# A change to a kernel

A Trainium2 kernel in raw Bass. Each change is traced through the code before it is run; then its result is given, and at the end why.

## The inputs

From the reference program:

~~~python
D_MODEL = 1024
BATCH = 1
SEQ = 256
DEPTH = 1
N_HEADS_ATTN = 8
HEAD_DIM = 64
ATTN_WIDTH = N_HEADS_ATTN * HEAD_DIM
MOBA_BLOCK = 256
MOBA_TOPK = 3
Q_CHUNK = 32
ROPE_THETA = 500000.0
ROT_DIM = HEAD_DIM // 4
CONV_WIDTH = 512
CONV_K = 3
N_BRANCH = 2
IN_COLS = 3 * ATTN_WIDTH + 3 * CONV_WIDTH + N_BRANCH * D_MODEL
N_GROUPS = 4
EXPERTS_PER_GROUP = 8
N_EXPERTS = N_GROUPS * EXPERTS_PER_GROUP
TOPK_IN_GROUP = 2
D_EXPERT = 512
MOE_BLOCK = 128
N_MOD = 6
EPS = 1e-6
PLE_DIM = 256
HG_HEADS = 4
HG_DK = 128
HG_DV = 128
HG_KW = HG_HEADS * HG_DK
HG_VW = HG_HEADS * HG_DV
HG_CHUNK = 64
FOX_HEADS = 8
FOX_DH = 64
FOX_W = FOX_HEADS * FOX_DH
FOX_BLOCK = 128
D_FF = ((-(-8 * D_MODEL // 3) + 255) // 256) * 256
OFF_HG_Q = 0
OFF_HG_F = OFF_HG_Q + HG_KW
OFF_HG_I = OFF_HG_F + HG_KW
OFF_HG_G = OFF_HG_I + HG_VW
OFF_FOX_Q = OFF_HG_G + HG_VW
OFF_FOX_K = OFF_FOX_Q + FOX_W
OFF_FOX_V = OFF_FOX_K + FOX_W
OFF_FOX_F = OFF_FOX_V + FOX_W
OFF_GATE = OFF_FOX_F + FOX_HEADS
def setup_inputs(seed=0):
    out = dict(first_inputs(seed))
    for name, value in second_inputs(seed + 1).items():
        if name != "x":
            out[name + "_2"] = value
    return out
def setup_inputs(seed=0):
    import zlib
    import numpy as np
    out = dict(_drawn_inputs(seed))
    spreads = {}
    factors = {'g_norm1': 4.88,
     'g_norm2': 12.185,
     'g_q': 38.724,
     'g_k': 33.949,
     'conv_b': 37.905,
     'b_rg': 200.0,
     'b_re': 64.0,
     'norm_mix_g_2': 5.412,
     'hg_lb_logits_2': 8.0,
     'hg_onorm_g_2': 31.927,
     'fox_q_norm_g_2': 168.137,
     'fox_k_norm_g_2': 184.277,
     'norm_ffn_g_2': 23.02,
     'norm_ple_g_2': 200.0,
     'p_2': 10.075,
     'w_ple_gate_2': 21.269,
     'w_ple_proj_2': 10.056,
     'fox_f_bias_2': 7.11}
    for name, (base, spread) in spreads.items():
        noise = np.random.default_rng([zlib.crc32(name.encode()), seed]).standard_normal(out[name].shape)
        drawn = base * np.exp(spread * noise) if base else spread * noise
        out[name] = __import__('jax').numpy.asarray(drawn.astype(out[name].dtype))
    for name, factor in factors.items():
        out[name] = (out[name] * factor).astype(out[name].dtype)
    return out
~~~

## The kernel

This version passes the check below. Parts that the changes do not touch are left out, as marked.

~~~python
from contextlib import ExitStack
import concourse.bass as bass
from concourse import mybir
import numpy as np
F32 = mybir.dt.float32
I32 = mybir.dt.int32
F32R = mybir.dt.float32r
ALU = mybir.AluOpType
ACT = mybir.ActivationFunctionType
AX = mybir.AxisListType
P = 128
D = 1024
KD = D // P
T = 256
TT = T // P
HEADS = 8
DH = 64
# ... lines 18 to 20 left out
CT = CW // P
GROUPS = 4
PER_GROUP = 8
EXPERTS = GROUPS * PER_GROUP
ROUTES = GROUPS + EXPERTS
PAIRS = EXPERTS // 2
# ... lines 27 to 32 left out
HG = 4
# ... lines 34 to 36 left out
COL = 512
SLOTS = 6
SLOT = KD * COL
LEVELS = [64, 32, 16, 8, 4, 2, 1]
SC = 3 * P
C_IDENT = 0
C_ONES = C_IDENT + P
# ... lines 44 to 49 left out
C_LEVEL = C_UPTO + P
C_IOTA = C_LEVEL + len(LEVELS) * P
C_ALL = C_IOTA + CAP
PARAM_ROWS = [("c", KD), ("b_ada", 6 * KD), ("g_norm1", KD), ("conv_w", 3 * CT), ("conv_b", CT),
              ("norm_mix_g_2", KD), ("hg_lb_logits_2", 2 * HG), ("hg_onorm_g_2", 1), ("norm_ffn_g_2", KD),
              ("norm_ple_g_2", KD)]
PARAM_AT = {}
PARAM_N = 0
for _name, _rows in PARAM_ROWS:
    PARAM_AT[_name] = PARAM_N
# ... lines 60 to 76 left out
    for table, at in ((np.cos(angle), C_COS), (np.sin(angle), C_SIN)):
# ... lines 78 to 80 left out
    def __init__(self, psum, first, count, order, done, free, released, uncounted=()):
        self.psum, self.first, self.count, self.done, self.free = psum, first, count, done, free
        self.index = {name: n for n, name in enumerate(order)}
        assert len(self.index) == len(order)
        self.order, self.claimed = order, 0
        self.done_at, self.released = {}, {}
# ... lines 87 to 97 left out
    def claim(self, pe, name):
        assert self.index[name] == self.claimed, (name, self.order[self.claimed])
        self.claimed += 1
        if self.index[name] >= self.count:
            pe.wait_ge(*self.released[self.order[self.index[name] - self.count]])
        return self.bank(name)
    def ready(self, engine, name):
        engine.wait_ge(self.done, self.done_at[name])
        return self.bank(name)
# ... lines 107 to 109 left out
def two_blocks(nc, A, consts, out):
    with ExitStack() as ctx:
# ... lines 112 to 117 left out
        def sem(name):
            if name not in sems:
                sems[name] = ctx.enter_context(nc.semaphore(name))
            return sems[name]
        ps = ctx.enter_context(nc.psum_tensor("ps", [P, 8, 512], F32))
        ring = sb("ring", [P, SLOTS, SLOT])
        cst = sb("cst", [P, C_ALL])
        prow = sb("prow", [P, P])
# ... lines 126 to 128 left out
        hr = sb("hr", [P, KD, T])
# ... lines 130 to 133 left out
        ga2b = sb("ga2b", [P, D])
# ... lines 135 to 137 left out
        acc = sb("acc", [P, 2, COL])
        cpad = sb("cpad", [P, KD, 32])
        wr = sb("wr", [P, KD, ROUTES])
        wfox = sb("wfox", [P, KD, HEADS])
        br = sb("br", [P, ROUTES])
        gain = sb("gain", [P, 4, DH])
        fbias = sb("fbias", [P, HEADS])
# ... lines 145 to 150 left out
        sc_c = sb("sc_c", [P, 4, KD])
        mod = sb("mod", [P, 6 * KD])
        scale1 = sb("scale1", [P, KD])
        scale2 = sb("scale2", [P, KD])
        ffnmod = sb("ffnmod", [P, 3, KD])
# ... lines 156 to 167 left out
        twin = {name: ctx.enter_context(nc.sbuf_tensor(name + "_r", shape, F32R if dt == F32 else dt))
                for name, shape, dt in layout}
        ident = cst[:, C_IDENT:C_IDENT + P]
        ones = cst[:, C_ONES:C_ONES + P]
        causal = cst[:, C_CAUSAL:C_CAUSAL + SC]
        before = cst[:, C_BEFORE:C_BEFORE + P]
# ... lines 174 to 178 left out
        def pc(name, at=0, n=None):
# ... lines 180 to 191 left out
        ga1b = part(0, 4)
# ... lines 193 to 200 left out
        xnT = gates_flat[:, 0:KD * T].rearrange("p (k t) -> p k t", t=T)
# ... lines 202 to 205 left out
        lead_h, rest_h = twin["hl"], twin["hr"]
        wf_lead, wf_rest = (twin["wfs"][:, n, :, :] for n in range(2))
        S = part(0, 1).rearrange("p (t c) -> p t c", t=TT)
# ... lines 209 to 253 left out
        TH = [(t, h) for t in range(TT) for h in range(2)]
        UNITS1 = [f"{name}{u}" for name in ("q", "k", "v", "xb", "cg", "bg") for u in range(2)]
        UNITS1 += [f"gate{n}{t}" for n in range(4) for t in range(TT)]
# ... lines 257 to 263 stand in the diff
        dense_order += [f"ffn{m}{t}" for m in range(FFN_CHUNKS) for t in range(TT)]
        dense_order += [f"down{t}{h}" for t, h in TH] + [f"ple{c}{t}" for c, t in WO]
# ... lines 266 to 274 left out
        ATT_STEPS = HEADS + 3
# ... lines 276 to 288 stand in the diff
            if name == "xb1":
# ... lines 290 to 300 stand in the diff
        level_units = {n: [n] if n != "diag" else ["diaga", "diagb"] for n in level_names}
        LEVEL_AT = {unit: n for n, unit in enumerate(UNITS2[UNITS2.index("fv0"):][:len(level_names)])}
# ... lines 303 to 325 left out
        small_order += [f"xf{t}{h}" for t, h in TH]
        small_order += [f"at{m}" for m in range(FFN_CHUNKS - 2)] + ["ppt", f"at{FFN_CHUNKS - 2}"]
# ... lines 328 to 334 stand in the diff
            for name, ready in (("xb", "xb_ready"), ("bg", "yb_ready"), ("hf", "hf_scaled"), ("hq", "hq_scaled")):
                dense_released[f"{name}{u}"] = sem(ready), u + 1
            dense_released[f"moe{2 * u}"] = sem("x2_left"), u + 1
            dense_released[f"moe{2 * u + 1}"] = sem("x2_right"), u + 1
# ... lines 339 to 353 left out
        small_released = {"cT": (sem("c_ready"), 1), "params": (sem("pcol_ready"), 1), "rsb": (sem("rsb_ready"), 1),
                          "fox": (sem("fox_z"), TT), "ppt": (sem("pt_rest"), 1)}
        for n, (t, h) in enumerate(TH):
# ... lines 357 to 361 left out
            for i, name in enumerate(("xm", "xf", "xp")):
                small_released[f"{name}{t}{h}"] = sem("norm_rest"), TT * KD * i + 4 * n + 4
        for u in range(2):
            small_released[f"ho{u}"] = sem("ho_read"), u + 1
            small_released[f"yt{u}"] = sem("hy_rest"), u + 1
# ... lines 367 to 376 stand in the diff
            for tag in ("", "_b"):
                small_released[f"pt{tag}{h}"] = sem("pT_ready"), h + 1 + HEADS * SECOND[tag]
                small_released[f"pv{tag}{h}"] = sem("values_rest"), h + 1 + HEADS * SECOND[tag]
        for m in range(FFN_CHUNKS):
            small_released[f"at{m}"] = sem("act_rest"), m + 1
        dense = Rotation(ps, 0, 4, dense_order, sem("dense_done"), [sem(f"dense_free{b}") for b in range(4)],
                         dense_released, [f"moe{n}" for n in range(4)])
        small = Rotation(ps, 4, 4, small_order, sem("small_done"), [sem(f"small_free{b}") for b in range(4)],
                         small_released)
        GA, GB, HA, HB = (ps[:, 4 + b, :] for b in range(4))
        chunks, slot_of, arrive_at = {}, {}, {}
        landed, busy = [0] * SLOTS, [None] * SLOTS
        holds = {}
        def cols(w, at, n=COL):
            return w[:, at:at + n].rearrange("(k p) n -> p k n", p=P)
        def rows_of(w, at=0, n=None):
            return w[at:w.shape[0] if n is None else at + n, :].rearrange("(k p) n -> p k n", p=P)
        def wide(slot):
            return ring[:, slot, :].rearrange("p (k n) -> p k n", k=KD)
        def tall(slot):
            return ring[:, slot, :].rearrange("p (k n) -> p k n", n=D)
        def chunk(name, slot, loads, released):
            holds[name], busy[slot] = busy[slot], released
            chunks[name], slot_of[name] = loads, slot
            landed[slot] += 16 * len(loads)
            arrive_at[name] = landed[slot]
        def after(unit):
            return dense.done, dense.done_at[unit]
        def small_after(unit):
# ... lines 406 to 440 stand in the diff
        busy[3], busy[5] = after("pb11"), after("wo11")
        moe_holds = [busy[slot] for slot in MOE_SLOT]
        moe_in_base = []
        for slot, name in zip(MOE_SLOT, MOE_USED):
# ... lines 445 to 468 left out
        slot = ROT2[(len(split_chunks) - 15) % 3]
        chunk("pproj", slot, [(tall(slot)[:, 0:2, :], rows_of(A["w_ple_proj_2"][0]))], small_after("pp11"))
        DOWN = []
        for n in range(0, FFT, 4):
# ... lines 473 to 477 left out
            slot = ROT2[(len(split_chunks) - 15) % 3]
# ... lines 479 to 484 left out
        def fourth(row, h, j):
            return row[:, h * COL:(h + 1) * COL].rearrange("p (q j) -> p j q", j=4)[:, j, :]
        chunk_in = [sem(f"chunk_in{s}") for s in range(SLOTS)]
        spare_in = [sem(f"spare_in{s}") for s in range(SLOTS)]
        M = {name: m for m, name in enumerate(split_chunks)}
# ... lines 490 to 498 stand in the diff
        IN_ARENA = {M["wo0"]: "pv7", M["wo_b1"]: "pv_b7"}
        gates_r = flat(twin["gates"][:, :, :], "p t c -> p (t c)")
        def lead_home(m):
# ... lines 502 to 507 left out
            at = 3 if m < 14 else 1
            return at, ring_r[:, at, :]
# ... lines 510 to 516 stand in the diff
            before_ = [n for n in range(m) if lead_home(n)[0] == lead_home(m)[0]]
            n = before_[-1]
# ... lines 519 to 523 left out
        def halves(m):
            size, slot = split_size[m], slot_of[split_chunks[m]]
# ... lines 526 to 534 left out
        def lead_w(m, at, n=COL):
            return lead_home(m)[1][:, at:at + n]
        def rest_w(m, at, n=COL):
# ... lines 538 to 550 left out
        def _(sp_):
            def load(name):
                if holds[name] is not None:
                    sp_.wait_ge(*holds[name])
# ... lines 555 to 564 stand in the diff
                sp_.wait_ge(*moe_holds[n])
                expert_load(sp_, n, 0, chunk_in)
            sp_.wait_ge(sem("flag_ready"), 1)
# ... lines 568 to 585 left out
            for n, (c, t) in enumerate(WO):
                sp_.wait_ge(sem("out_ready"), n + 1)
                sp_.dma_start(out[0, t * P:(t + 1) * P, c * COL:(c + 1) * COL],
                              x[:, t, c * COL:(c + 1) * COL]).then_inc(sem("out_sent"), 16)
            sp_.wait_ge(sem("out_sent"), 64)
# ... lines 591 to 608 stand in the diff
                    pool.wait_ge(sem("w_lead"), lead_done[m + 1])
                    for a in (0, HALF_SLOT // 2):
                        b = a + HALF_SLOT // 2
                        nc.gpsimd.tensor_tensor(rest[:, a:b], w[:, a:b], lead[:, a:b].bitcast(F32),
# ... lines 613 to 618 stand in the diff
                rest_weights(m)
# ... lines 620 to 626 left out
        def _(pe):
            mm = nc.tensor.matmul
# ... lines 629 to 648 left out
            def channel_tiles(name, chunk_name, u, h_ready):
                m = M[chunk_name]
                o = dense.claim(pe, name)
                for j in range(2):
                    at = (2 * u + j) * P
# ... lines 654 to 659 left out
            def branch_rows(name, chunk_name, t, h, y_lead, y_rest):
# ... lines 661 to 666 left out
                last.then_inc(dense.done, 1)
            def transposes(name, row, h):
                o = small.claim(pe, name)
# ... lines 670 to 699 stand in the diff
                for u in range(2):
                    o = small.claim(pe, f"{name}{u}")
# ... lines 702 to 707 left out
            def scores(tag, h):
# ... lines 709 to 712 left out
                if SECOND[tag]:
                    pe.wait_ge(sem("fox_c_ready"), 1)
                    first, second = (fz[:, 0, t * HEADS + h:t * HEADS + h + 1].to_broadcast([P, P]) for t in range(TT))
                    for n, (t, s) in enumerate(((0, 0), (1, 0), (1, 1))):
                        into = o[:, n * P:(n + 1) * P]
# ... lines 718 to 765 left out
            pe.wait_ge(sem("first_in"), 16)
# ... lines 767 to 789 stand in the diff
                    channel_tiles(name, chunk_name, u, h1_ready)
# ... lines 791 to 794 left out
                if name == "xb1":
# ... lines 796 to 805 stand in the diff
                for k in range(KD):
# ... lines 807 to 810 left out
                last.then_inc(dense.done, 1)
# ... lines 812 to 835 stand in the diff
            pe.wait_ge(sem("route_in"), 96)
# ... lines 837 to 1099 left out
                    norm_transposes("xp", x4_ready, TH[2:4])
                token_rows(f"ple{c}{t}", f"ple{c}", t, lambda t, k: (sem("norm_rest"), 2 * TT * KD + KD * t + k + 1))
# ... lines 1102 to 1114 stand in the diff
                    af(sp[:, h % 4, a:b], sp[:, h % 4, a:b], ACT.Exp, bias=aneg[:, h, t:t + 1], scale=SCALE,
# ... lines 1116 to 1151 left out
            def norm_leads(name, gain_name, units):
                for t, h in units:
                    src = small.ready(act_, f"{name}{t}{h}")
                    for j in range(4):
                        k = 4 * h + j
                        af(lead_h[:, k, t * P:(t + 1) * P], src[:, j * P:(j + 1) * P], ACT.Identity,
                           scale=pc(gain_name, k, 1)).then_inc(sem("norm_lead"), 1)
            def merged_leads(tag, t):
                for h in range(2):
# ... lines 1161 to 1208 stand in the diff
                    lead_weights(M[name] + 1)
# ... lines 1210 to 1213 left out
                elif name.startswith("gate"):
                    n = int(name[4])
                    src = dense.ready(act_, unit)
                    af(gates[:, u, n * COL:(n + 1) * COL], src, ACT.Tanh, scale=0.5).then_inc(sem("gates_ready"), 1)
                if unit in ("v1", "xb1"):
                    which, dst = ("tq", qT) if unit == "v1" else ("tk", kT)
                    for i in range(2):
# ... lines 1221 to 1244 stand in the diff
                copy_out(x1T[:, t, h * COL:(h + 1) * COL], small, f"x1t{t}{h}", "x1T_ready")
            def x1_permuted(t, h):
                af(xp[:, t, 4 * h:4 * h + 4, :], x[:, t, h * COL:(h + 1) * COL].rearrange("p (q j) -> p j q", j=4),
                   ACT.Copy).then_inc(sem("xp_ready"), 1)
# ... lines 1249 to 1285 left out
            act_.wait_ge(sem("fox_in"), 32)
# ... lines 1287 to 1418 left out
        def _(dve):
            v = nc.vector
            chain = [0]
            def link(ins):
                chain[0] += 1
                ins.then_inc(sem("dve_chain"), 1)
                dve.wait_ge(sem("dve_chain"), chain[0])
# ... lines 1426 to 1499 left out
            def rest_weights(m):
                w, rest, lead = halves(m)[0]
                dve.wait_ge(sem("w_lead"), lead_done[m] + 1)
                v.tensor_tensor(rest, w, lead.bitcast(F32), ALU.subtract).then_inc(sem("w_rest_a"), 1)
            def gated_a(tag, t, h):
                src = dense.ready(dve, f"pa{tag}{t}{h}")
                dve.wait_ge(sem("gates_ready"), TT * h + t + 1 + 8 * SECOND[tag])
                g = gates[:, t, h * COL:(h + 1) * COL]
                v.scalar_tensor_tensor(g, g, 1.0, src, ALU.add, ALU.mult).then_inc(sem("pa_done"), 1)
# ... lines 1509 to 1538 left out
            v.tensor_copy(cpad[:, :, 0], sc_c[:, 3, :]).then_inc(sem("cpad_ready"), 1)
# ... lines 1540 to 1544 left out
            dve.wait_ge(sem("x_in"), 16)
# ... lines 1546 to 1550 left out
            link(v.tensor_tensor(lbt[:, 7, :], lbt[:, 2, :], lbt[:, 6, :], ALU.mult))
# ... lines 1552 to 1604 stand in the diff
                    dve.wait_ge(sem("xb_ready"), u + 1)
# ... lines 1606 to 1619 left out
                if n in (6, 7):
                    u = n - 6
                    dve.wait_ge(sem("yb_lead"), u + 1)
                    v.tensor_tensor(two_tiles(yb_r, u), two_tiles(ybT, u), two_tiles(yb_l, u).bitcast(F32),
# ... lines 1624 to 1633 stand in the diff
            v.scalar_tensor_tensor(scale2[:, :], mod[:, 4 * KD:5 * KD], 1.0, ffnmod[:, 2, :], ALU.add,
                                   ALU.mult).then_inc(sem("scale2_ready"), 1)
            dve.wait_ge(sem("scale2_ready"), 1)
            dve.wait_ge(sem("route_in"), 96)
            small.ready(dve, "pv7")
            for k in range(KD):
                v.tensor_scalar(wrs[:, k, :], wr[:, k, :], scale2[:, k:k + 1], None, ALU.mult).then_inc(sem("wrs_ready"), 1)
            rest_weights(M["pb"])
            for t, h in TH:
                gated_a("", t, h)
            rest_weights(M["wo0"])
            for t, h in TH[0:3]:
                gated_b("", t, h)
            merged_rests("", 0)
# ... lines 1648 to 1650 left out
            dve.wait_ge(sem("ga_ready"), 2)
            wo_tmp = sp_flat[:, COL:2 * COL]
            for n, (c, t) in enumerate(WO):
# ... lines 1654 to 1658 left out
                into = x[:, t, c * COL:(c + 1) * COL]
# ... lines 1660 to 1662 left out
                    release(v.tensor_tensor(brx, src[:, 0:ROUTES], br[:, :], ALU.add), small, "rb")
# ... lines 1664 to 1726 left out
            dve.wait_ge(sem("ga_ready"), 4)
# ... lines 1728 to 1742 left out
                    dve.wait_ge(sem("moe_w3_used"), i + done + 1)
# ... lines 1744 to 2002 left out
~~~

## The check

Each version is built for the chip and then run in the instruction-level simulator with its race detector on. The run must end, and the outputs must be finite and agree with the reference within bounds. A version can fail by a data race, a semaphore race, a deadlock, NaN or inf, wrong values, a read of memory that it has not written, or a refusal by the build. The simulator fills memory that was never written with NaN and refuses most reads of bytes that still belong to an earlier tile. The race detector takes semaphore waits and drains, with what follows from them, as order. Queue order serves between TensorE's matmuls and transposes, except in the row-tile case below; on another engine it does not order a compute instruction's write after an earlier compute instruction's read, whatever the distance. It also counts as data races, when nothing orders them, two engines on one PSUM bank and 32-partition quadrant, reads included; two matmuls from different row tiles of one tiling mode into one bank and quadrant; and two Pool instructions in which different Q7 cores both read or both write the same 16 partitions, the cores being counted from each operand's start partition. A wait on an engine's compute instruction covers its earlier compute instructions. Most reads of SBUF or PSUM bytes last written under another tensor's name are refused, padding included.

## Change 1, to the kernel above

~~~diff
--- before.py
+++ after.py
@@ -257,7 +257,7 @@
         UNITS2 = [f"{name}{u}" for name in ("fq", "hf", "hq", "fk", "fv", "hi", "hg") for u in range(2)]
         UNITS2 += [f"gate_b{n}{t}" for n in range(4) for t in range(TT)]
         FFN_CHUNKS = DFF // (COL // 2)
-        dense_order = UNITS1 + [f"pa{t}{h}" for t, h in TH] + [f"pb{t}{h}" for t, h in TH]
+        dense_order = ["g1"] + UNITS1 + [f"pa{t}{h}" for t, h in TH] + [f"pb{t}{h}" for t, h in TH]
         dense_order += [f"wo{c}{t}" for c, t in WO] + [f"moe{n}" for n in range(4)]
         dense_order += UNITS2 + [f"pa_b{t}{h}" for t, h in TH] + [f"pb_b{t}{h}" for t, h in TH]
         dense_order += [f"wo_b{c}{t}" for c, t in WO]
@@ -276,13 +276,12 @@
         att1 = [attention_names(n, "") for n in range(ATT_STEPS)]
         att2 = [attention_names(n, "_b") for n in range(ATT_STEPS)]
         ATT1_AT = {unit: n for n, unit in enumerate(UNITS1[UNITS1.index("cg0"):][:ATT_STEPS])}
-        ADA_AT = {"cg0": 6, "bg0": 7, "gate10": 8, "gate20": 9, "gate30": 4}
-        ARAW_AT = {"gate21": 4, "gate31": 5}
-        ADA_ORDER = [0, 1, 2, 3, 6, 7, 8, 9, 4, 5, 10, 11]
-        ADA_PE = (0, 1, 2, 3, 4, 5, 10, 11)
+        PAIR_AT = {"q1": ("g2", 0), "k1": ("g2", 1), "v1": ("g2", 2), "xb1": ("g2", 3)}
+        PAIR_AT.update({f"gate{n}0": ("g3", n) for n in range(4)})
+        ROW_AT = {"cg0": 4, "cg1": 5, "bg0": 10, "bg1": 11}
+        ADA_GROUPS = {"g1": (0, 1, 2, 3), "g2": (10, 11, 4, 5), "g3": (6, 7, 8, 9)}
         ADA_ROWS = (4, 5, 10, 11)
-        small_order = ["cT", "params", "araw0", "araw1", "ada0"] + [f"xt{t}{h}" for t, h in TH]
-        small_order += ["araw2", "ada1", "araw3", "ada2", "ada3"]
+        small_order = ["cT", "params"] + [f"xt{t}{h}" for t, h in TH] + ["cols_g1"]
         for name in UNITS1:
             if name == "v1":
                 small_order += ["tq0", "tq1"]
@@ -290,11 +289,11 @@
                 small_order += ["tk0", "tk1"]
             if name in ATT1_AT:
                 small_order += att1[ATT1_AT[name]]
-            if name in ADA_AT:
-                small_order.append(f"ada{ADA_AT[name]}")
-            if name in ARAW_AT:
-                small_order.append(f"araw{ARAW_AT[name]}")
-        small_order += ["ada5", "araw10", "ada10", "mt00", "mt01", "araw11", "mt10", "mt11", "ada11", "x1t00", "x1t01", "rb",
+            if name in ROW_AT:
+                small_order.append(f"ada{ROW_AT[name]}")
+            if name in PAIR_AT:
+                small_order.append("%s_%d" % PAIR_AT[name])
+        small_order += ["cols_g3", "mt00", "mt01", "mt10", "mt11", "x1t00", "x1t01", "rb",
                         "x1t10", "lgt0", "x1t11", "lgt1", "rank"]
         n_block1 = len(small_order)
         level_names = ["cross"] + [f"lev{m}" for m in LEVELS] + ["diag"]
@@ -328,7 +327,7 @@
         small_order += [f"pp{t}{h}" for t, h in TH] + [f"at{FFN_CHUNKS - 1}"] + [f"xp{t}{h}" for t, h in TH]
         def rows_ready(name, u):
             return sem(f"{name[-1]}_rows"), u + 1 + 2 * (name[0] == "f")
-        dense_released = {}
+        dense_released = {"g1": (sem("acc_copied"), 1)}
         for u in range(2):
             for name in ("q", "k", "v", "fq", "fk", "fv", "hi"):
                 dense_released[f"{name}{u}"] = rows_ready(name, u)
@@ -367,10 +366,12 @@
             for tag in ("", "_b"):
                 small_released[f"tq{tag}{u}"] = sem("qT_ready"), u + 1 + 2 * SECOND[tag]
                 small_released[f"tk{tag}{u}"] = sem("kT_ready"), u + 1 + 2 * SECOND[tag]
-        for n, c in enumerate(ADA_PE):
-            small_released[f"araw{c}"] = sem("acc_act"), n + 1
-        for n, c in enumerate(c for c in ADA_ORDER if c not in ADA_ROWS):
-            small_released[f"ada{c}"] = sem("mod_raw"), n + 1
+        for n, group in enumerate(("g2", "g3")):
+            small_released[f"{group}_0"] = sem("acc_copied"), n + 2
+            for m in range(1, 4):
+                small_released[f"{group}_{m}"] = sem("acc_added"), 3 * n + m
+        for n, group in enumerate(("g1", "g3")):
+            small_released[f"cols_{group}"] = sem("mod_raw"), n + 1
         for n, c in enumerate(ADA_ROWS):
             small_released[f"ada{c}"] = sem("ga_ready"), n + 1
         for h in range(HEADS):
@@ -406,35 +407,51 @@
             return small.done, small.done_at[unit]
         w_ada, w_in, w_in2 = A["w_ada"][0], A["w_in"][0], A["w_in_2"][0]
         split_chunks, last_unit, split_size = [], [], []
-        def ada(c, slot):
-            if c in ADA_PE:
-                released = small_after(f"araw{c}")
-            else:
-                released = sem("acc_dve"), 1 + [a for a in ADA_ORDER if a not in ADA_PE].index(c)
-            chunk(f"ada{c}", slot, [(wide(slot), cols(w_ada, c * COL))], released)
+        pairs_loaded = [0]
+        def ada(group, n, slot):
+            loads, at = [], 0
+            for c, size in ((0, 4),) if group == "g1" else ((10, 2), (4, 2)) if group == "g2" else ((6, 4),):
+                src = w_ada[2 * n * P:2 * (n + 1) * P, c * COL:(c + size) * COL].rearrange("(k p) n -> p k n", p=P)
+                loads.append((pair_of(slot)[:, :, at:at + size * COL], src))
+                at += size * COL
+            pairs_loaded[0] += 1
+            chunk(f"{group}_{n}", slot, loads, (sem("ada_pairs"), pairs_loaded[0]))
+        def pair_of(slot):
+            return ring[:, slot, :].rearrange("p (k n) -> p k n", k=2)
         def weights(name, slot, loads, unit, size=SLOT):
             split_chunks.append(name)
             last_unit.append(unit)
             split_size.append(size)
             chunk(name, slot, loads, after(unit))
         IN1 = dict(q=0, k=1, v=2, xb=3, bg=4, cg=5, gate0=6, gate1=7, gate2=8, gate3=9)
-        for c, slot in ((0, 4), (1, 3), (2, 5)):
-            ada(c, slot)
         ROT1 = (1, 2, 0)
-        LATE = {"q": (3,), "v": (6,), "bg": (7,), "gate0": (8,), "gate2": (9,)}
-        for n, name in enumerate(("q", "k", "v", "xb", "cg", "bg", "gate0", "gate1", "gate2", "gate3")):
-            slot = ROT1[n % 3]
+        ROT_NAMES = ("q", "k", "v", "xb", "cg", "bg", "gate0", "gate1", "gate2", "gate3")
+        def columns_in(name):
+            slot = ROT1[ROT_NAMES.index(name) % 3]
             weights(name, slot, [(wide(slot), cols(w_in, IN1[name] * COL))], name + "1")
-            for c in LATE.get(name, ()):
-                ada(c, 0 if c == 3 else 4)
-        ada(4, 4)
+        ada("g1", 0, 5)
+        ada("g1", 1, 3)
+        columns_in("q")
+        ada("g1", 2, 4)
+        ada("g1", 3, 0)
+        columns_in("k")
+        columns_in("v")
+        ada("g2", 0, 4)
+        for n, name in enumerate(("xb", "cg", "bg")):
+            columns_in(name)
+            ada("g2", n + 1, 4)
+        columns_in("gate0")
+        ada("g3", 0, 4)
+        columns_in("gate1")
+        columns_in("gate2")
+        ada("g3", 1, 4)
+        columns_in("gate3")
         weights("pa", 2, [(tall(2), rows_of(A["w_pa"][0]))], "pa11")
+        ada("g3", 2, 4)
         weights("pb", 0, [(tall(0), rows_of(A["w_pb"][0]))], "pb11")
-        ada(5, 4)
+        ada("g3", 3, 4)
         weights("wo0", 1, [(wide(1), cols(A["w_o"][0], 0))], "wo01")
-        ada(10, 4)
         weights("wo1", 2, [(wide(2), cols(A["w_o"][0], COL))], "wo11")
-        ada(11, 4)
         loads1 = list(chunks)
         MOE_SLOT = (4, 3, 0, 5, 1, 2)
         MOE_USED = ("w1_used", "w1_used", "w3_used", "w3_used", "ys1_done", "ys1_done")
@@ -490,9 +507,8 @@
         def arrived(engine, name):
             engine.wait_ge(chunk_in[slot_of[name]], arrive_at[name])
             return slot_of[name]
-        acc_n = {c: n for n, c in enumerate(ADA_ORDER)}
-        def ada_acc(c):
-            return acc[:, acc_n[c] % 2, :]
+        def ada_acc(group):
+            return acc[:, int(group == "g2"), :]
         ring_r = twin["ring"]
         arena_r = twin["arena"]
         HALF_SLOT = SLOT // 2
@@ -510,7 +526,7 @@
         def lead_holds(m):
             if m in IN_ARENA:
                 return small_after(IN_ARENA[m])
-            first = {0: small_after("araw2"), 1: small_after("araw1"), 14: (sem("moe_w3_used"), PAIRS),
+            first = {0: (sem("ada_pairs"), 1), 1: (sem("ada_pairs"), 2), 14: (sem("moe_w3_used"), PAIRS),
                      15: (sem("moe_ys1_done"), PAIRS), M["ple1"]: (sem("down_chunks"), 4)}
             if m in first:
                 return first[m]
@@ -555,10 +571,10 @@
                 for view, src in chunks[name]:
                     sp_.dma_start(view, src).then_inc(chunk_in[slot_of[name]], 16)
             sp_.dma_start(cst[:, 0:C_FIRST], consts[:, 0:C_FIRST]).then_inc(sem("first_in"), 16)
-            load("ada0")
-            sp_.dma_start(x[:, :, :], A["x"][0].rearrange("(t p) d -> p t d", p=P)).then_inc(sem("x_in"), 16)
-            for name in loads1[1:]:
+            for name in loads1:
                 load(name)
+                if name == "g1_1":
+                    sp_.dma_start(x[:, :, :], A["x"][0].rearrange("(t p) d -> p t d", p=P)).then_inc(sem("x_in"), 16)
                 if name == "k":
                     sp_.dma_start(cst[:, C_FIRST:], consts[:, C_FIRST:]).then_inc(sem("cst_in"), 16)
             for n in (1, 2, 0, 4, 3, 5):
@@ -591,18 +607,19 @@
         @block.gpsimd
         def _(pool):
             nc.gpsimd.memset(uT[:, :, 0:2], 0.0).then_inc(sem("pad_ready"), 1)
-            pool.dma_start(br[:, 0:GROUPS], A["b_rg"].to_broadcast([P, GROUPS])).then_inc(sem("route_in"), 16)
-            pool.dma_start(br[:, GROUPS:], A["b_re"].to_broadcast([P, EXPERTS])).then_inc(sem("route_in"), 16)
-            for h in range(2):
-                rows = slice(h * COL, (h + 1) * COL)
-                for name, at, n in (("w_rg", 0, GROUPS), ("w_re", GROUPS, EXPERTS)):
-                    pool.dma_start(wr[:, 4 * h:4 * h + 4, at:at + n],
-                                   A[name][0, rows].rearrange("(p j) n -> p j n", p=P)).then_inc(sem("route_in"), 16)
-            for n, src in enumerate((A["b_ada"][0, 3 * D:4 * D], A["b_ada"][0, 4 * D:5 * D], A["g_norm2"][0, :])):
-                pool.dma_start(ffnmod[:, n, :].rearrange("p (h j) -> p h j", h=2),
-                               src.rearrange("(h p j) -> p h j", p=P, j=4)).then_inc(sem("ffnmod_in"), 16)
-            pool.dma_start(wfox[:, :, :], cols(w_in2, 3584, HEADS)).then_inc(sem("fox_in"), 16)
-            pool.dma_start(fbias[:, :], A["fox_f_bias_2"].to_broadcast([P, HEADS])).then_inc(sem("fox_in"), 16)
+            def small_loads():
+                pool.dma_start(br[:, 0:GROUPS], A["b_rg"].to_broadcast([P, GROUPS])).then_inc(sem("route_in"), 16)
+                pool.dma_start(br[:, GROUPS:], A["b_re"].to_broadcast([P, EXPERTS])).then_inc(sem("route_in"), 16)
+                for h in range(2):
+                    rows = slice(h * COL, (h + 1) * COL)
+                    for name, at, n in (("w_rg", 0, GROUPS), ("w_re", GROUPS, EXPERTS)):
+                        pool.dma_start(wr[:, 4 * h:4 * h + 4, at:at + n],
+                                       A[name][0, rows].rearrange("(p j) n -> p j n", p=P)).then_inc(sem("route_in"), 16)
+                for n, src in enumerate((A["b_ada"][0, 3 * D:4 * D], A["b_ada"][0, 4 * D:5 * D], A["g_norm2"][0, :])):
+                    pool.dma_start(ffnmod[:, n, :].rearrange("p (h j) -> p h j", h=2),
+                                   src.rearrange("(h p j) -> p h j", p=P, j=4)).then_inc(sem("ffnmod_in"), 16)
+                pool.dma_start(wfox[:, :, :], cols(w_in2, 3584, HEADS)).then_inc(sem("fox_in"), 16)
+                pool.dma_start(fbias[:, :], A["fox_f_bias_2"].to_broadcast([P, HEADS])).then_inc(sem("fox_in"), 16)
             def rest_weights(m):
                 if len(halves(m)) == 2:
                     w, rest, lead = halves(m)[1]
@@ -613,6 +630,8 @@
                                                 ALU.subtract).then_inc(sem("w_rest_b"), 1)
             for m in range(M["fq"]):
                 rest_weights(m)
+                if m == M["v"]:
+                    small_loads()
             dense.ready(pool, "pb11")
             nc.gpsimd.memset(scT, 0.0).then_inc(sem("scores_zeroed"), 1)
             for m in range(M["fq"], M["pproj"]):
@@ -670,30 +689,35 @@
                 for j in range(4):
                     last = nc.tensor.transpose(o[:, j * P:(j + 1) * P], row[:, h * COL + j * P:h * COL + (j + 1) * P], ident)
                 last.then_inc(small.done, 1)
-            def modulation_sums(c):
-                arrived(pe, f"ada{c}")
-                w = wide(slot_of[f"ada{c}"])
-                o = small.claim(pe, f"araw{c}")
-                for k in range(KD):
-                    j = k % 4
-                    last = mm(o[32 * j:32 * j + 32, :], lhsT=cpad[:, k, :], rhs=w[:, k, :], start=k < 4, stop=k >= 4)
+            def modulation_pair(group, n, o, start, stop):
+                arrived(pe, f"{group}_{n}")
+                w = pair_of(slot_of[f"{group}_{n}"])
+                for k in range(2):
+                    for i in range(4):
+                        last = mm(o[32 * i:32 * i + 32, :], lhsT=cpad[:, 2 * n + k, :], rhs=w[:, k, i * COL:(i + 1) * COL],
+                                  start=start and k == 0, stop=stop and k == 1)
+                last.then_inc(sem("ada_pairs"), 1)
+            def late_pair(group, n):
+                o = small.claim(pe, f"{group}_{n}")
+                modulation_pair(group, n, o, True, True)
+                nc.tensor.nop().then_inc(small.done, 1)
+            def modulation_row(c):
+                o = small.claim(pe, f"ada{c}")
+                pe.wait_ge(sem("acc_added"), 3)
+                at = 32 * ADA_GROUPS["g2"].index(c)
+                for j in range(COL // P):
+                    r = PARAM_AT["b_ada"] + c * (COL // P) + j
+                    mm(o[:, j * P:(j + 1) * P], lhsT=ident[:, at:at + 1].to_broadcast([P, P]),
+                       rhs=ada_acc("g2")[:, j * P:(j + 1) * P], start=True, stop=False)
+                    last = mm(o[:, j * P:(j + 1) * P], lhsT=ident[0:PARAM_N, r:r + 1].to_broadcast([PARAM_N, P]),
+                              rhs=prow[0:PARAM_N, :], start=False, stop=True)
                 last.then_inc(small.done, 1)
-            def modulation(c):
-                o = small.claim(pe, f"ada{c}")
-                if c in ADA_PE:
-                    pe.wait_ge(sem("acc_act"), ADA_PE.index(c) + 1)
-                else:
-                    pe.wait_ge(sem("acc_dve"), c - 5)
-                if c in ADA_ROWS:
-                    for j in range(COL // P):
-                        r = PARAM_AT["b_ada"] + c * (COL // P) + j
-                        mm(o[:, j * P:(j + 1) * P], lhsT=ones, rhs=ada_acc(c)[:, j * P:(j + 1) * P], start=True, stop=False)
-                        last = mm(o[:, j * P:(j + 1) * P], lhsT=ident[0:PARAM_N, r:r + 1].to_broadcast([PARAM_N, P]),
-                                  rhs=prow[0:PARAM_N, :], start=False, stop=True)
-                else:
-                    for j in range(COL // P):
-                        columns = ada_acc(c)[:, j * P:(j + 1) * P] if c < 6 else fourth(ada_acc(c), 0, j)
-                        last = mm(o[:, j:j + 1], lhsT=columns, rhs=ones[:, 0:1], start=True, stop=True)
+            def modulation_columns(group):
+                o = small.claim(pe, f"cols_{group}")
+                pe.wait_ge(*((sem("acc_copied"), 1) if group == "g1" else (sem("acc_added"), 6)))
+                for j in range(COL // P):
+                    columns = ada_acc(group)[:, j * P:(j + 1) * P] if group == "g1" else fourth(ada_acc(group), 0, j)
+                    last = mm(o[:, 4 * j:4 * j + 4], lhsT=columns, rhs=ident[:, 0:P:32], start=True, stop=True)
                 last.then_inc(small.done, 1)
             def head_transposes(name, row, ready, count):
                 pe.wait_ge(sem(ready), count)
@@ -767,23 +791,22 @@
             pe.wait_ge(sem("c_in"), 16)
             o = small.claim(pe, "cT")
             nc.tensor.transpose(o[:, 0:KD], prow[0:KD, :], ident[0:KD, 0:KD]).then_inc(small.done, 1)
+            pe.wait_ge(sem("cpad_ready"), 1)
+            g1 = dense.claim(pe, "g1")
+            modulation_pair("g1", 0, g1, True, False)
+            modulation_pair("g1", 1, g1, False, False)
             pe.wait_ge(sem("params_in"), 16 * (len(PARAM_ROWS) - 1))
             o = small.claim(pe, "params")
             nc.tensor.transpose(o[:, 0:PARAM_N], prow[0:PARAM_N, :], ident[0:PARAM_N, 0:PARAM_N]).then_inc(small.done, 1)
-            pe.wait_ge(sem("cpad_ready"), 1)
-            modulation_sums(0)
-            modulation_sums(1)
-            modulation(0)
             for t, h in TH:
                 pe.wait_ge(sem("xn_ready"), t + 1)
                 transposes(f"xt{t}{h}", xn[:, t, :], h)
-            modulation_sums(2)
-            modulation(1)
-            modulation_sums(3)
-            modulation(2)
-            modulation(3)
+            modulation_pair("g1", 2, g1, False, False)
+            modulation_pair("g1", 3, g1, False, True)
+            nc.tensor.nop().then_inc(dense.done, 1)
+            modulation_columns("g1")
             def h1_ready(t, k):
-                return sem("h1_rest"), k + 1
+                return sem("h1_rest"), KD * t + k + 1
             for name in UNITS1:
                 chunk_name, u = name[:-1], int(name[-1])
                 if chunk_name in ("xb", "cg", "bg"):
@@ -796,10 +819,10 @@
                     head_transposes("tk", krow, "k_normed", 1)
                 if name in ATT1_AT:
                     attention_step("", att1[ATT1_AT[name]])
-                if name in ADA_AT:
-                    modulation(ADA_AT[name])
-                if name in ARAW_AT:
-                    modulation_sums(ARAW_AT[name])
+                if name in ROW_AT:
+                    modulation_row(ROW_AT[name])
+                if name in PAIR_AT:
+                    late_pair(*PAIR_AT[name])
             def out_rows(tag, c, t):
                 m = M[f"wo{tag}{c}"]
                 o = dense.claim(pe, f"wo{tag}{c}{t}")
@@ -812,24 +835,18 @@
             pe.wait_ge(sem("values_rest"), HEADS)
             for t, h in TH:
                 branch_rows(f"pa{t}{h}", "pa", t, h, ya_l, ya_r)
-                if (t, h) == (0, 0):
-                    modulation(5)
-                if (t, h) == (1, 0):
-                    modulation_sums(10)
             pe.wait_ge(sem("yb_rest"), 2)
             for t, h in TH:
                 if (t, h) == (1, 1):
                     merged_transposes("", 0)
                 branch_rows(f"pb{t}{h}", "pb", t, h, yb_l, yb_r)
                 if (t, h) == (0, 0):
-                    modulation(10)
+                    modulation_columns("g3")
             def x1_ready(t, h):
                 return sem("x1_ready"), 2 * t + h + 1
             out_rows("", 0, 0)
-            modulation_sums(11)
             merged_transposes("", 1)
             out_rows("", 1, 0)
-            modulation(11)
             out_rows("", 0, 1)
             route_transposes(TH[0:2])
             o = small.claim(pe, "rb")
@@ -1102,13 +1119,11 @@
         @block.scalar
         def _(act_):
             af = nc.scalar.activation
-            for name, n in PARAM_ROWS:
-                a = A[name]
+            def param_load(name):
+                a, at = A[name], PARAM_AT[name]
                 rows = {2: "a (k p) -> (a k) p", 3: "a b (k p) -> (a b k) p"}[len(a.shape)]
-                act_.dma_start(prow[PARAM_AT[name]:PARAM_AT[name] + n, :],
+                act_.dma_start(prow[at:at + dict(PARAM_ROWS)[name], :],
                                a.rearrange(rows, p=P)).then_inc(sem("c_in" if name == "c" else "params_in"), 16)
-            for n, name in enumerate(("g_q", "g_k", "fox_q_norm_g_2", "fox_k_norm_g_2")):
-                act_.dma_start(gain[:, n, :], A[name].to_broadcast([P, DH])).then_inc(sem("gain_in"), 16)
             def exps(tag, h):
                 act_.wait_ge(sem("max_ready"), h + 1 + HEADS * SECOND[tag])
                 for t, (a, b) in enumerate(((0, P), (P, SC))):
@@ -1161,48 +1176,50 @@
                     src = small.ready(act_, f"mt{tag}{t}{h}")
                     af(lead_h[:, 4 * h:4 * h + 4, t * P:(t + 1) * P], src.rearrange("p (k t) -> p k t", t=P),
                        ACT.Copy).then_inc(sem("merged_lead"), 1)
+            param_load("c")
             src = small.ready(act_, "cT")
             af(sc_c[:, 0, :], src[:, 0:KD], ACT.Copy).then_inc(sem("c_ready"), 1)
             act_.wait_ge(sem("c_ready"), 1)
             af(sc_c[:, 1, :], sc_c[:, 0, :], ACT.Tanh, scale=0.5).then_inc(sem("tanh_c_ready"), 1)
+            for name, _ in PARAM_ROWS[1:]:
+                param_load(name)
+            for n, name in enumerate(("g_q", "g_k", "fox_q_norm_g_2", "fox_k_norm_g_2")):
+                act_.dma_start(gain[:, n, :], A[name].to_broadcast([P, DH])).then_inc(sem("gain_in"), 16)
             src = small.ready(act_, "params")
             af(pcol[:, :], src[:, 0:PARAM_N], ACT.Copy).then_inc(sem("pcol_ready"), 1)
             for t, h in TH:
                 square(t, h, 0, lambda t, h: (sem("x_in"), 16))
             act_.wait_ge(sem("lb_sub_ready"), 1)
             af(lbt[:, 2:4, :], lbt[:, 0:2, :], ACT.Exp).then_inc(sem("lb_exp_ready"), 1)
-            def modulation_acc(c):
-                src = small.ready(act_, f"araw{c}")
-                n = acc_n[c]
-                if n >= 2:
-                    small.ready(act_, f"ada{ADA_ORDER[n - 2]}")
-                af(ada_acc(c), src, ACT.Copy).then_inc(sem("acc_act"), 1)
-            def modulation_out(c):
-                src = small.ready(act_, f"ada{c}")
-                if c in ADA_ROWS:
-                    half = c % 2
-                    into = (ga1b if c < 6 else ga2b)[:, half * COL:(half + 1) * COL]
-                    af(into, src, ACT.Identity, scale=0.5 if c < 6 else 1.0).then_inc(sem("ga_ready"), 1)
-                else:
-                    n = COL // P
-                    af(mod[:, c * n:(c + 1) * n], src[:, 0:n], ACT.Copy).then_inc(sem("mod_raw"), 1)
-            modulation_acc(0)
-            modulation_acc(1)
-            modulation_out(0)
             for t, h in TH:
                 src = small.ready(act_, f"xt{t}{h}")
                 af(xnT[:, 4 * h:4 * h + 4, t * P:(t + 1) * P], src.rearrange("p (k t) -> p k t", t=P),
                    ACT.Copy).then_inc(sem("xnT_ready"), 1)
-            modulation_acc(2)
-            modulation_out(1)
             lead_weights(0)
-            modulation_acc(3)
-            modulation_out(2)
-            modulation_out(3)
+            def modulation_sums(group):
+                if group == "g1":
+                    src = dense.ready(act_, "g1")
+                else:
+                    src = small.ready(act_, f"{group}_0")
+                if group == "g3":
+                    small.ready(act_, "cols_g1")
+                af(ada_acc(group), src, ACT.Copy).then_inc(sem("acc_copied"), 1)
+            def modulation_columns(group):
+                src = small.ready(act_, f"cols_{group}")
+                c = ADA_GROUPS[group][0]
+                af(mod[:, 4 * c:4 * c + 16].rearrange("p (c j) -> p c j", c=4),
+                   src[:, 0:16].rearrange("p (j c) -> p c j", c=4), ACT.Copy).then_inc(sem("mod_raw"), 1)
+            def modulation_row(c):
+                src = small.ready(act_, f"ada{c}")
+                into = (ga1b if c < 6 else ga2b)[:, (c % 2) * COL:(c % 2 + 1) * COL]
+                af(into, src, ACT.Identity, scale=0.5 if c < 6 else 1.0).then_inc(sem("ga_ready"), 1)
+            modulation_sums("g1")
+            modulation_columns("g1")
             act_.wait_ge(sem("scale1_ready"), 1)
-            for k in range(KD):
-                af(lead_h[:, k, :], xnT[:, k, :], ACT.Identity, bias=mod[:, k:k + 1],
-                   scale=scale1[:, k:k + 1]).then_inc(sem("h1_lead"), 1)
+            for t in range(TT):
+                for k in range(KD):
+                    af(lead_h[:, k, t * P:(t + 1) * P], xnT[:, k, t * P:(t + 1) * P], ACT.Identity, bias=mod[:, k:k + 1],
+                       scale=scale1[:, k:k + 1]).then_inc(sem("h1_lead"), 1)
             for unit in UNITS1:
                 name, u = unit[:-1], int(unit[-1])
                 if u == 0:
@@ -1221,24 +1238,20 @@
                         copy_out(two_tiles(dst, i), small, f"{which}{i}", f"{which[1]}T_ready")
                 if unit in ATT1_AT:
                     attention_step("", att1[ATT1_AT[unit]], ya_l)
-                if unit in ADA_AT:
-                    modulation_out(ADA_AT[unit])
-                if unit in ARAW_AT:
-                    modulation_acc(ARAW_AT[unit])
+                if unit in ROW_AT:
+                    modulation_row(ROW_AT[unit])
+                if unit in PAIR_AT and PAIR_AT[unit][1] == 0:
+                    modulation_sums(PAIR_AT[unit][0])
                 if unit == "gate00":
                     for n in range(2):
                         act_.wait_ge(sem("yb_ready"), n + 1)
                         af(two_tiles(yb_l, n), two_tiles(ybT, n), ACT.Copy).then_inc(sem("yb_lead"), 1)
             lead_weights(M["pb"])
-            modulation_out(5)
             lead_weights(M["wo0"])
-            modulation_acc(10)
-            modulation_out(10)
+            modulation_columns("g3")
             lead_weights(M["wo1"])
             merged_leads("", 0)
-            modulation_acc(11)
             merged_leads("", 1)
-            modulation_out(11)
             def x1_ready(t, h):
                 return sem("x1_ready"), 2 * t + h + 1
             def x1_columns(t, h):
@@ -1552,53 +1565,50 @@
             link(v.tensor_scalar(lbt[:, 4, :], lbt[:, 7, :], -1.0, 1.0, ALU.mult, ALU.add))
             link(v.tensor_scalar(oghalf[:, :], pc("hg_onorm_g_2"), 0.5, None, ALU.mult))
             rest_weights(0)
-            def modulation(c, half):
-                into, w = ada_acc(c), wide(slot_of[f"ada{c}"])
-                if half == 0:
-                    arrived(dve, f"ada{c}")
-                    small.ready(dve, f"ada{ADA_ORDER[acc_n[c] - 2]}")
-                    link(v.tensor_scalar(into, w[:, 0, :], sc_c[:, 3, 0:1], None, ALU.mult))
-                for k in range(1, 4) if half == 0 else range(4, KD):
-                    last = v.scalar_tensor_tensor(into, w[:, k, :], sc_c[:, 3, k:k + 1], into, ALU.mult, ALU.add)
-                    if k < KD - 1:
-                        link(last)
-                if half == 1:
-                    last.then_inc(sem("acc_dve"), 1)
-            dve.wait_ge(sem("mod_raw"), 4)
+            def modulation_sums(group, n):
+                src = small.ready(dve, f"{group}_{n}")
+                before_ = 3 * (group == "g3") + n - 1
+                dve.wait_ge(*((sem("acc_added"), before_) if n > 1 else (sem("acc_copied"), 2 + (group == "g3"))))
+                v.tensor_tensor(ada_acc(group), src, ada_acc(group), ALU.add).then_inc(sem("acc_added"), 1)
+            dve.wait_ge(sem("mod_raw"), 1)
             link(v.tensor_tensor(mod[:, 0:2 * KD], mod[:, 0:2 * KD], pc("b_ada", 0, 2 * KD), ALU.add))
             link(v.scalar_tensor_tensor(scale1[:, :], mod[:, KD:2 * KD], 1.0, pc("g_norm1"), ALU.add, ALU.mult))
             v.tensor_copy(rs[:, 9, :], rs[:, 0, :]).then_inc(sem("scale1_ready"), 1)
             dve.wait_ge(sem("xnT_ready"), 4)
-            for n in range(KD + 2):
-                if n < KD:
-                    v.tensor_scalar(hr[:, n, :], xnT[:, n, :], scale1[:, n:n + 1], mod[:, n:n + 1], ALU.mult,
-                                    ALU.add).then_inc(sem("h1_full"), 1)
-                if n >= 2:
-                    k = n - 2
-                    dve.wait_ge(sem("h1_full"), k + 1)
-                    dve.wait_ge(sem("h1_lead"), k + 1)
-                    v.tensor_tensor(rest_h[:, k, :], hr[:, k, :], lead_h[:, k, :].bitcast(F32),
-                                    ALU.subtract).then_inc(sem("h1_rest"), 1)
+            for t in range(TT):
+                rows = slice(t * P, (t + 1) * P)
+                for n in range(KD + 2):
+                    if n < KD:
+                        v.tensor_scalar(hr[:, n, rows], xnT[:, n, rows], scale1[:, n:n + 1], mod[:, n:n + 1], ALU.mult,
+                                        ALU.add).then_inc(sem("h1_full"), 1)
+                    if n >= 2:
+                        k = n - 2
+                        dve.wait_ge(sem("h1_full"), KD * t + k + 1)
+                        dve.wait_ge(sem("h1_lead"), KD * t + k + 1)
+                        v.tensor_tensor(rest_h[:, k, rows], hr[:, k, rows], lead_h[:, k, rows].bitcast(F32),
+                                        ALU.subtract).then_inc(sem("h1_rest"), 1)
             rest_weights(M["k"])
             rest_weights(M["v"])
+            modulation_sums("g2", 1)
             dve.wait_ge(sem("gain_in"), 64)
             dve.wait_ge(sem("cst_in"), 16)
             dve.wait_ge(sem("q_rows"), 2)
             head_norm(qrow, 0, True, "q_normed")
             rest_weights(M["xb"])
+            modulation_sums("g2", 2)
             dve.wait_ge(sem("k_rows"), 2)
             head_norm(krow, 1, True, "k_normed")
             rest_weights(M["cg"])
-            modulation(6, 0)
-            modulation(6, 1)
+            modulation_sums("g2", 3)
             dve.wait_ge(sem("pad_ready"), 1)
             def conv(c):
                 w = lambda tap: pc("conv_w", tap * CT + c, 1)
                 link(v.tensor_scalar(xbT[:, c, :], uT[:, c, 0:T], w(0), pc("conv_b", c, 1), ALU.mult, ALU.add))
                 for tap in (1, 2):
                     link(v.scalar_tensor_tensor(xbT[:, c, :], uT[:, c, tap:tap + T], w(tap), xbT[:, c, :], ALU.mult, ALU.add))
-            ADA_STEPS = {0: (7, 0), 2: (7, 1), 3: (8, 0), 4: (8, 1), 6: (9, 0), 7: (9, 1)}
             for n in range(HEADS + 4):
+                if n in (7, 9, 11):
+                    modulation_sums("g3", (n - 5) // 2)
                 if n in (1, 2):
                     u = n - 1
                     src = dense.ready(dve, f"cg{u}")
@@ -1624,10 +1634,8 @@
                                     ALU.subtract).then_inc(sem("yb_rest"), 1)
                 if n in (0, 2, 4, 6, 8):
                     rest_weights(M["bg"] + n // 2)
-                if n in ADA_STEPS:
-                    modulation(*ADA_STEPS[n])
             rest_weights(M["pa"])
-            dve.wait_ge(sem("mod_raw"), 8)
+            dve.wait_ge(sem("mod_raw"), 2)
             dve.wait_ge(sem("ffnmod_in"), 48)
             link(v.tensor_tensor(mod[:, 3 * KD:5 * KD], mod[:, 3 * KD:5 * KD], ffnmod[:, 0:2, :].rearrange("p a k -> p (a k)"),
                                  ALU.add))
~~~

### Trace

1. The hunks, in order.
- `dense_order` gains "g1" at index 0, so every dense bank moves by one.
- The ADA tables become `PAIR_AT`, `ROW_AT`, `ADA_GROUPS`; `small_order` is rewritten.
- Releases: `g1` on `acc_copied`, pairs on `acc_copied`/`acc_added`, `cols_*` on `mod_raw`.
- `ada()` loads row pairs of `w_ada` into slots 5, 3, 4, 0, then 4, released by `ada_pairs`; `acc` is indexed by group.
- `lead_holds` 0 and 1 move to `ada_pairs`.
- SP moves the `x` load after `g1_1`; Pool moves its small loads after `rest_weights(M["v"])`.
- PE gets `modulation_pair`, `late_pair`, `modulation_row`, `modulation_columns`; `h1_ready` counts by token tile.
- ACT loads `c` first and copies sums, columns and rows.
- DVE adds pairs, splits `hr`/`rest_h` by tile, and waits `mod_raw` 1 and 2 instead of 4 and 8.

2. Ring slots. `ada` numbers the pairs 1 to 12: g1 1-4, g2 5-8, g3 9-12. PE runs them in that order: four g1, then q1, k1, v1, xb1, then gate00, gate10, gate20, gate30. Slot 4 holds g1_2 (3), then g2_0 waits 3, g2_1 waits 5, g2_2 6, g2_3 7, g3_0 8, g3_1 9, g3_2 10, g3_3 11. Slot 0: g1_3, then `v` waits 4. Does SP's single queue block? `load("pa")` waits gate11 before g3_2 loads, and PE needs g3_2 only after gate20. `load("pb")` waits gate21 before g3_3, needed after gate30. No cycle among the loads.

3. Values of a pair. The output `o[32 * i:32 * i + 32, :]` is column tile i, one quadrant each, K=128, M=32, N=512 fp32, one bank. For g1, start is set only at n=0, k=0 in each quadrant and stop at n=3, k=1. The Trainium skill's PSUM page makes the clear per bank and quadrant, so the four groups do not clear one another. If column 0 of `cpad` carries the signal, row 32i holds chunk i. `rhs=ident[:, 0:P:32]` then gives `o[m, 4j+i] = acc[32i, 128j+m]`, and ACT's `"p (j c) -> p c j"` lands it at `mod[:, 4c+j]`: columns 0-15 for g1, 24-39 for g3. `ident[:, at:at+1]` broadcast picks row 0, 32, 64 or 96 for chunks 10, 11, 4, 5, matching the two loads of g2. Right.

4. Accumulator order. acc[0] is written by g1, read by `cols_g1`, then rewritten by g3 only after `small.ready(act_, "cols_g1")`. DVE adds wait `acc_copied` 2 or 3, then `acc_added` 1, 2 and 4, 5. PE rows wait 3 and columns 6. Bank releases agree: g3_1 gives 3*1+1 = 4. Closed.

5. Completion by nop. `nc.tensor.nop().then_inc(small.done, 1)` follows the matmuls, and ACT or DVE then reads that bank. The Trainium skill's PSUM page says an increment on a trailing nop may fire while a matmul is in flight. Does the check object? Its stated rule is that a wait on an engine's compute instruction covers its earlier compute instructions, which would cover a nop on PE's stream. This is a chip hazard and a possible, not certain, report here. It stays open.

6. Small claim order. PE claims cT, params, xt00..xt11, cols_g1; then g2_0 at q1, g2_1 at k1, tq0, tq1, g2_2, tk0, tk1, g2_3, the attention names with ada4/5/10/11, and g3_n. That matches `small_order`. After the units, `cols_g3` precedes mt00 in the list; PE claims it after pb00 and mt00 before pb11. The assertion in `claim` holds.

7. Early start. PE now waits `cpad_ready` before the params transpose. DVE's lines before `cpad` are partly left out; the printed `sc_c` chain needs only cT and Tanh. No cycle is visible there.

8. The h1 tiles. DVE and ACT both count KD*t + k + 1: first 1, middle 9 (t=1, k=0), last 16. q0 waits 1-8, q1 waits 9-16. Later channel tiles follow q1 on PE, so all 16 are met. Closed.

9. DVE during attention. `modulation_sums("g3", 1)` runs at n=7 and waits for the pair after gate10 (step 6). The rests for gate1 and gate2 come at n=4 and 6, before n=7 and n=9; gate3 comes at n=8, before n=11 waits on gate30. Those printed waits form no loop.

10. The second `mod_raw` wait. Who supplies value 2? ACT's only two sources are `modulation_columns("g1")` and `modulation_columns("g3")`. The second reads `small.ready(act_, "cols_g3")`, so PE must have run `modulation_columns("g3")`. On PE that stands in the pb loop:
`branch_rows(f"pb{t}{h}", ...)` then `if (t, h) == (0, 0): modulation_columns("g3")`.
So pb00 must be issued first.

11. What does pb00 need? The dense order has pa00, pa01, pa10, pa11, pb00 consecutively, and the dense rotation has 4 banks. Adding "g1" shifts every index by one and keeps that distance of 4. `claim` does `pe.wait_ge(*self.released[self.order[self.index[name] - self.count]])`, so pb00's bank is pa00's, free once pa00 has been read. The printed reader of pa00 is `gated_a`: `dense.ready(dve, f"pa{tag}{t}{h}")`, ending in `.then_inc(sem("pa_done"), 1)`, on DVE. The exact release entry is among lines left out, but a valid release must follow that read. The body of `branch_rows` is left out too; pb's first weight half comes from DVE's `rest_weights(M["pb"])`, a second reason for the same wait.

12. Where is DVE then? Its order after the loop is `rest_weights(M["pa"])`, `dve.wait_ge(sem("mod_raw"), 2)`, `ffnmod_in`, the scale2 work, wrs, `rest_weights(M["pb"])`, then `for t, h in TH: gated_a("", t, h)`. Both `gated_a` and the pb rest come after the wait for 2. With `mod_raw` at 1, DVE stops there. PE issues pa00 to pa11 into four banks, passes `yb_rest` 2 (given inside the DVE loop), and stops in pb00's claim. ACT reaches `small.ready(act_, "cols_g3")` at the latest and stops.

13. Did the old arrangement have this loop? DVE then waited `mod_raw` 8: chunks 0-3 and 6-9. Chunk 9 was at `ADA_AT` "gate30", inside the unit loop and before pa00, so PE supplied it without any pb work. The old items after pa and pb were 5, 10 and 11, row chunks counted by `ga_ready`, which DVE waits for later. The change moves a `mod_raw` producer behind pb00 but leaves the DVE wait ahead of the gating.

14. Could another engine release it? Pool's `rest_weights` gives only `w_rest_b`, and SP only loads and, at the end, stores to `out`. Neither increments `mod_raw`, and no printed Pool or SP line reads the pa banks.

15. Weighing. The cycle DVE (mod_raw 2) → ACT (cols_g3) → PE (after pb00) → DVE (gated_a, pb rest) depends on no timing and should hold on every schedule. The nop completion is only a possible race under the stated rule. The forecast is a hang at the start of the pb products.

Verdict before the run: it deadlocks (chance of passing: 4 in 100).

### Result

The version failed with a data race.

~~~text
PsumBankConflict: PSUM bank conflict (core 0): Activation READ(ps) and the earlier PE WRITE(ps) both use PSUM bank 0, partitions 0-31, and nothing orders them: the earlier instruction is PE instruction #47 and engine Activation is only synchronized with PE instructions through #34.
Prior Instruction I-519 :  PE Matmult out=[dt.float32@ps_set:[[4096, 32], [1, 512]]] in=[dt.float32@ring_set+2048:[[24576, 128], [1, 512]], dt.float32@cpad_set+224:[[256, 128], [1, 32]]] start_tensor_calc=False stop_tensor_calc=True tile_size=(128, 32) tile_position=(0, 0) 
Current Instruction I-5991 : ACT Activation wait:S[dense_done]>=1 out=[dt.float32@acc_set:[[1024, 128], [1, 512]]] in=[dt.float32@ps_set:[[4096, 128], [1, 512]], 0, 1, 0] func=ActivationFunctionType.Copy  update:S[acc_copied]++1
~~~

## Trying a fix

Step 5 found this: PE #47, a `g1` matmul of `modulation_pair`, increments only `ada_pairs`; the `dense_done` that Activation awaits comes from a nop, covering PE through #34. `late_pair` repeats it. Here the matmuls should signal completion. Step 10's `mod_raw` cycle also needs `cols_g3` before pb00.

~~~diff
--- before.py
+++ after.py
@@ -408,5 +408,4 @@
         w_ada, w_in, w_in2 = A["w_ada"][0], A["w_in"][0], A["w_in_2"][0]
         split_chunks, last_unit, split_size = [], [], []
-        pairs_loaded = [0]
         def ada(group, n, slot):
             loads, at = [], 0
@@ -415,6 +414,9 @@
                 loads.append((pair_of(slot)[:, :, at:at + size * COL], src))
                 at += size * COL
-            pairs_loaded[0] += 1
-            chunk(f"{group}_{n}", slot, loads, (sem("ada_pairs"), pairs_loaded[0]))
+            if group != "g1":
+                released = small_after(f"{group}_{n}")
+            else:
+                released = (sem("ada_pairs"), n + 1) if n < 3 else after("g1")
+            chunk(f"{group}_{n}", slot, loads, released)
         def pair_of(slot):
             return ring[:, slot, :].rearrange("p (k n) -> p k n", k=2)
@@ -697,9 +699,8 @@
                         last = mm(o[32 * i:32 * i + 32, :], lhsT=cpad[:, 2 * n + k, :], rhs=w[:, k, i * COL:(i + 1) * COL],
                                   start=start and k == 0, stop=stop and k == 1)
-                last.then_inc(sem("ada_pairs"), 1)
+                last.then_inc(small.done if group != "g1" else dense.done if stop else sem("ada_pairs"), 1)
             def late_pair(group, n):
                 o = small.claim(pe, f"{group}_{n}")
                 modulation_pair(group, n, o, True, True)
-                nc.tensor.nop().then_inc(small.done, 1)
             def modulation_row(c):
                 o = small.claim(pe, f"ada{c}")
@@ -804,5 +805,4 @@
             modulation_pair("g1", 2, g1, False, False)
             modulation_pair("g1", 3, g1, False, True)
-            nc.tensor.nop().then_inc(dense.done, 1)
             modulation_columns("g1")
             def h1_ready(t, k):
@@ -837,10 +837,9 @@
                 branch_rows(f"pa{t}{h}", "pa", t, h, ya_l, ya_r)
             pe.wait_ge(sem("yb_rest"), 2)
+            modulation_columns("g3")
             for t, h in TH:
                 if (t, h) == (1, 1):
                     merged_transposes("", 0)
                 branch_rows(f"pb{t}{h}", "pb", t, h, yb_l, yb_r)
-                if (t, h) == (0, 0):
-                    modulation_columns("g3")
             def x1_ready(t, h):
                 return sem("x1_ready"), 2 * t + h + 1
~~~

Each final matmul now raises the count its reader awaits, and slot holds use the same counts, so both PSUM and ring reads are covered. Producing `cols_g3` before pb00 breaks the `mod_raw` cycle while keeping `small_order`. The main remaining risk is `ga1b`, written at cg0 instead of gate30, in an arena whose other users are partly left out. Passing is more likely than not. Chance of passing: 66 in 100.

The patched version passed the check.

The pass confirms the two repairs together: completion counts raised by matmuls, and `cols_g3` before pb00. No run tested either alone, nor on a chip. It cures the fault; PE's wait for `acc_added` 6 now stands ahead of pb00. Two slips: #47, at tile position (0, 0), carries no increment; `last`, the i=3 matmul, does. Nor does the nop cover PE through #34: counted along PE's printed code, with the `cT` transpose as 1, #34 is the last transpose of `xt11`, which ACT had already awaited through `small.ready`. Calling `ga1b`'s home an arena guesses at left-out `part`. No further place shows.

## Why change 1 failed

The deciding rule is the Trainium skill's PSUM page: a semaphore increment on a trailing nop is not a completion signal; attach it to the producing matmul. Before the change the last matmul of `modulation_sums` itself carried `last.then_inc(small.done, 1)`.

A chip is harmed too: by that page the increment can fire in flight, and PE writing while ACT reads one bank and quadrant raises `PSUM_COLLISION` with wrong data.

The trace in hindsight. Step 5 went wrong. It cited the page on the nop, then stretched "a wait on an engine's compute instruction covers its earlier compute instructions" to a sequencer-only nop and left the race "possible, not certain". The cited page already excludes a nop from completion, and no other printed wait ties ACT's g1 copy to the last matmul: `ada_pairs` is waited on only for loads and `lead_holds`. Step 15 then ranked the race below the deadlock, although g1's copy comes long before pb00, so it is met first in any case.

Steps 10 to 13 found a second fault that the printed code supports, though the release entry of pa00 and the body of `branch_rows` are left out. No run showed it alone. Step 13 misplaced one item: the old `ADA_AT` had chunk 9 at "gate20" and chunk 4 at "gate30"; chunk 9 still came before pa00, so its conclusion holds. The patched version does not have the second fault: PE issues `modulation_columns("g3")` before the pb loop, so the `mod_raw` wait no longer depends on work that DVE does after it. Step 4's "Closed" covered the counts on `acc` and the bank releases, not the nop-signalled reads. Step 3's formula `acc[32i, 128j+m]` holds for g1 only: for g3, `fourth` makes it `acc[32i, 4m+j]`.

To carry over. When a completion increment sits on a trailing `nop` and not on the engine instruction itself, treat whatever waits on it as unordered with that instruction, unless another wait or a drain orders the two. Rank such a race by where its reader stands in the run against any later deadlock.
